# A change to a kernel

A Trainium2 kernel in Tile. Each change is traced through the code before it is run; then its result is given, and at the end why.

## The inputs

From the reference program:

~~~python
D_MODEL = 2048
BATCH = 1
SEQ = 1024
DEPTH = 1
DEC_BATCH = 8
DEC_SEQ = 16
PAST_LEN = 1024
CHUNK = 64
Q_BLOCK = 128
D_MIX = D_MODEL
D_POOL = D_MIX // 2
POOL_WINDOWS = (2, 4, 8, 16)
N_POOL_GROUPS = len(POOL_WINDOWS)
POOL_GROUP = D_POOL // N_POOL_GROUPS
POOL_HIST = max(POOL_WINDOWS) - 1
N_HEADS = 8
D_NOPE = 128
D_ROPE = 64
D_V = 128
D_MLA = N_HEADS * D_V
Q_RANK = D_MODEL // 4
KV_RANK = D_MODEL // 8
D_PLE = 256
ROPE_THETA = 10000.0
EPS = 1e-6
ATTN_SCALE = (D_NOPE + D_ROPE) ** -0.5
NEG_INF = -1e30
D_IN = 2 * D_POOL + Q_RANK + KV_RANK + D_ROPE + D_MLA
SPLIT_IDX = (D_POOL, 2 * D_POOL, 2 * D_POOL + Q_RANK, 2 * D_POOL + Q_RANK + KV_RANK,
             2 * D_POOL + Q_RANK + KV_RANK + D_ROPE)
kernel_name = 'hymba_pool_mla_streaming_step'
_drawn_inputs = setup_inputs
def setup_inputs(seed: int = 0) -> dict:
    key = jax.random.key(seed)
    ks = jax.random.split(key, 32)
    f32 = jnp.float32
    def nrm(k, shape, scale=1.0):
        return jax.random.normal(k, shape, f32) * scale
    def gain(k, n):
        return 1.0 + 0.1 * jax.random.normal(k, (DEPTH, n), f32)
    return {
        'x_prompt': nrm(ks[0], (BATCH, SEQ, D_MODEL)),
        'x_sample': nrm(ks[1], (DEC_BATCH, DEC_SEQ, D_MODEL)),
        'cache_ckv': nrm(ks[2], (DEPTH, DEC_BATCH, PAST_LEN, KV_RANK)),
        'cache_krope': nrm(ks[3], (DEPTH, DEC_BATCH, PAST_LEN, D_ROPE)),
        'state_pool': nrm(ks[4], (DEPTH, DEC_BATCH, POOL_HIST, D_POOL)),
        'p_prompt': nrm(ks[5], (DEPTH, BATCH, SEQ, D_PLE)),
        'p_sample': nrm(ks[6], (DEPTH, DEC_BATCH, DEC_SEQ, D_PLE)),
        'norm_g': gain(ks[7], D_MODEL),
        'w_in': nrm(ks[8], (DEPTH, D_MODEL, D_IN), D_MODEL ** -0.5),
        'q_norm_g': gain(ks[9], Q_RANK),
        'w_uq': nrm(ks[10], (DEPTH, Q_RANK, N_HEADS * (D_NOPE + D_ROPE)), Q_RANK ** -0.5),
        'kv_norm_g': gain(ks[11], KV_RANK),
        'w_ukv': nrm(ks[12], (DEPTH, KV_RANK, N_HEADS * (D_NOPE + D_V)), KV_RANK ** -0.5),
        'q_nope_g': gain(ks[13], D_NOPE),
        'q_rope_g': gain(ks[14], D_ROPE),
        'k_nope_g': gain(ks[15], D_NOPE),
        'k_rope_g': gain(ks[16], D_ROPE),
        'w_pool': nrm(ks[17], (DEPTH, N_POOL_GROUPS, POOL_GROUP, POOL_GROUP), POOL_GROUP ** -0.5),
        'pool_scale': gain(ks[18], D_POOL),
        'w_out': nrm(ks[19], (DEPTH, D_MIX, D_MODEL), D_MIX ** -0.5),
        'ple_norm_g': gain(ks[20], D_MODEL),
        'w_ple_gate': nrm(ks[21], (DEPTH, D_MODEL, D_MODEL), D_MODEL ** -0.5),
        'b_ple_gate': nrm(ks[22], (DEPTH, D_MODEL), 0.01),
        'w_ple': nrm(ks[23], (DEPTH, D_PLE, D_MODEL), D_PLE ** -0.5),
    }
def setup_inputs(seed=0):
    import zlib
    import numpy as np
    out = dict(_drawn_inputs(seed))
    spreads = {}
    factors = {'cache_ckv': 3.057,
     'cache_krope': 5.722,
     'q_norm_g': 8.0,
     'q_nope_g': 8.0,
     'q_rope_g': 8.0,
     'k_nope_g': 8.0,
     'ple_norm_g': 3.262,
     'b_ple_gate': 53.412}
    for name, (base, spread) in spreads.items():
        noise = np.random.default_rng([zlib.crc32(name.encode()), seed]).standard_normal(out[name].shape)
        drawn = base * np.exp(spread * noise) if base else spread * noise
        out[name] = __import__('jax').numpy.asarray(drawn.astype(out[name].dtype))
    for name, factor in factors.items():
        out[name] = (out[name] * factor).astype(out[name].dtype)
    return out
~~~

## The kernel

This version passes the check below. Parts that the changes do not touch are left out, as marked.

~~~python
from contextlib import ExitStack
import concourse.bass as bass
from concourse import mybir
F32 = mybir.dt.float32
F32R = mybir.dt.float32r
I32 = mybir.dt.int32
AF = mybir.ActivationFunctionType
ALU = mybir.AluOpType
AX = mybir.AxisListType
PSUM = bass.MemoryType.PSUM
DRAM = bass.MemoryType.DRAM
D = 2048
SEQ = 1024
NB = 8
NS = 16
NTOK = SEQ + NB * NS
P = 128
KT = D // P
TB = 384
NT = NTOK // TB
HIST = 15
H = 8
DN = 128
DR = 64
QR = 512
KVR = 256
EPS = 1e-6
SCALE = (DN + DR) ** -0.5
NEG = -1e30
RSQRT_SEED = 1597463007.0
WKC = 4
GAINS = (("norm_g", KT), ("ple_norm_g", KT), ("q_norm_g", 4), ("kv_norm_g", 2), ("b_ple_gate", KT), ("pool_scale", 8),
         ("q_nope_g", 1), ("k_nope_g", 1))
class K:
    def __init__(self, tc, io):
        self.tc, self.nc, self.io = tc, tc.nc, io
        self.n = 0
        self.queue = []
    def later(self, gen):
        if next(gen, self) is not self:
            self.queue.append(gen)
    def tick(self):
        self.queue = [g for g in self.queue if next(g, self) is not self]
    def name(self, s):
        self.n += 1
        return f"{s}_{self.n}"
    def t(self, pool, shape, tag, dt=F32, **kw):
        return pool.tile(shape, dt, tag=tag, name=self.name(tag), **kw)
    def split(self, hi, lo, src, scale=None, eng=None):
        nc = self.nc
        eng = eng or nc.vector
        if scale is None:
            nc.scalar.activation(hi, src, AF.Copy)
            eng.tensor_tensor(lo, src, hi, ALU.subtract)
        else:
            nc.scalar.activation(hi, src, AF.Copy, scale=scale)
            eng.scalar_tensor_tensor(lo, src, scale, hi, ALU.mult, ALU.subtract)
    def mm3(self, out, sh, sl, mh, ml, start, stop):
        mm = self.nc.tensor.matmul
        mm(out, sh, mh, start=start, stop=False)
        mm(out, sl, mh, start=False, stop=False)
        self.last = mm(out, sh, ml, start=False, stop=stop)
    def rsqrt(self, pool, y, v, tag):
        ve = self.nc.vector
        shape = list(y.shape)
        a = self.t(pool, shape, tag + "a")
        ve.tensor_scalar(y.bitcast(I32), v.bitcast(I32), -0.5, RSQRT_SEED, ALU.mult, ALU.add)
        for _ in range(3):
            ve.tensor_tensor(a[:], y, y, ALU.mult)
            ve.scalar_tensor_tensor(a[:], a[:], -0.5, v, ALU.mult, ALU.mult)
            ve.scalar_tensor_tensor(y, a[:], 1.5, y, ALU.add, ALU.mult)
    def spread(self, pool, ps, out, r):
        nc = self.nc
        n = r.shape[1]
        rb = self.t(pool, [P, n, P], "sq")
        nc.vector.tensor_copy(rb[:], r[:].unsqueeze(2).to_broadcast([P, n, P]))
        for j in range(n):
            nc.tensor.transpose(ps[:, j * P:(j + 1) * P], rb[:, j, :], self.ident[:])
        nc.scalar.activation(out[:], ps[:, :n * P], AF.Copy)
def load_w(k, wp, src, chunks=range(KT // WKC), scales=None, bufs=5):
    nc = k.nc
    out = {}
    for c in chunks:
        raw = k.t(wp, [P, WKC, P], "wraw", bufs=3)
        nc.sync.dma_start(raw[:], src[:, c * WKC:(c + 1) * WKC, :])
        hi = k.t(wp, [P, WKC, P], "wh", F32R, bufs=bufs)
        lo = k.t(wp, [P, WKC, P], "wl", F32R, bufs=bufs)
        if scales is None:
            k.split(hi[:], lo[:], raw[:])
        else:
            for j in range(WKC):
                kt = c * WKC + j
                k.split(hi[:, j, :], lo[:, j, :], raw[:, j, :], scales[:, kt:kt + 1])
        out[c] = (hi, lo)
    return out
def project(k, ps, w, xh, xl, kts=range(KT)):
    for i, kt in enumerate(kts):
        hi, lo = w[kt // WKC]
        j = kt % WKC
        k.mm3(ps, hi[:, j, :], lo[:, j, :], xh[:, i, :], xl[:, i, :], i == 0, i == len(kts) - 1)
def phase1(k, sc):
    tc, nc, io = k.tc, k.nc, k.io
    es, left = ExitStack(), ExitStack()
    ap = [left.enter_context(tc.tile_pool(name="p1a", bufs=1, reuse_waits="tile")),
          es.enter_context(tc.tile_pool(name="p1b", bufs=1, side="right", reuse_waits="tile"))]
    wp = es.enter_context(tc.tile_pool(name="p1w", bufs=1, side="right", reuse_waits="tile"))
    rp = es.enter_context(tc.tile_pool(name="p1r", bufs=1, side="right", reuse_waits="tile"))
    mp = es.enter_context(tc.tile_pool(name="p1m", bufs=1, space=PSUM, reuse_waits="tile"))
    xh, xl = zip(*[[k.t(ap[t > 0], [P, KT, TB], f"A{t}{x}", F32R) for x in "hl"] for t in range(NT)])
    R = [k.t(rp, [P, TB], f"R{t}") for t in range(NT)]
    def mm_bank():
        return k.t(mp, [P, 512], "mm", bufs=4)
    def aux_bank():
        return k.t(mp, [P, 512], "aux", bufs=2)
    cts = [("ckv", 20), ("ckv", 21), ("kr", 0)] + [("cq", 16 + i) for i in range(4)]
    cts += [("gp", 8 + i) for i in range(8)] + [("u", i) for i in range(8)]
    def weights(kind, ct):
        if kind != "kr":
            return load_w(k, wp, io["w_in"][ct])
        out = []
        for c in range(KT // WKC):
            raw = k.t(wp, [P, WKC, DR], "wraw", bufs=3)
            nc.sync.dma_start(raw[:], io["w_kr"][:, c * WKC:(c + 1) * WKC, :])
            hl = k.t(wp, [P, WKC, P], "wh", F32R, bufs=5)
            k.split(hl[:, :, :DR], hl[:, :, DR:], raw[:])
            out.append(hl)
        return out
    k.ones = k.t(k.cp, [P, P], "ones")
    nc.vector.memset(k.ones[:], 1.0)
    nc.scalar.activation(k.ones[:], k.ones[:], AF.Copy)
    w0 = {}
    with tc.tile_pool(name="p1x", bufs=1, side="right", reuse_waits="tile") as xp:
        for t in range(NT):
            for a, b in ([(0, 1), (1, 2)] if t == 0 else [(0, 2)]) + [(j, j + 2) for j in range(2, KT, 2)]:
                raw = k.t(xp, [P, 2, TB], "xraw", bufs=8)
                nc.sync.dma_start(raw[:, :b - a, :], io["xT"][t][:, a:b, :])
                if t == 0 and a % WKC == 0:
                    w0.update(load_w(k, wp, io["w_in"][cts[0][1]], [a // WKC]))
                if t == 0 and a == 0:
                    consts(k)
                for i in range(a, b):
                    k.split(xh[t][:, i, :], xl[t][:, i, :], raw[:, i - a, :], k.norm_g[:, i:i + 1])
    nc.sync.dma_start(k.ident[:], io["ident"])
    stats = [(k.t(rp, [P, 3, 4], f"part{t}"), k.t(rp, [P, 3], f"ssq{t}"), k.t(rp, [P, 3], f"inv{t}")) for t in range(NT)]
    def row_factor(xp, t, j):
        part, v, r = stats[t]
        for i in range(4):
            raw = k.t(xp, [P, D // 4], "xnat", bufs=3)
            nc.scalar.dma_start(raw[:], io["xN"][3 * t + j][:, i * D // 4:(i + 1) * D // 4])
            nc.scalar.activation(raw[:], raw[:], AF.Square, accum_out=part[:, j, i:i + 1])
        if j == 2:
            nc.vector.tensor_reduce(v[:], part[:], AX.X, ALU.add)
            nc.vector.tensor_scalar(v[:], v[:], 1.0 / D, EPS, ALU.mult, ALU.add)
            k.rsqrt(xp, r[:], v[:], "rs")
            yield
            yield
            yield
            k.spread(xp, aux_bank(), R[t], r)
    def latent_factor(lp, kind, t, acc):
        yield
        yield
        a = aux_bank()
        for j in range(3):
            nc.tensor.matmul(a[:, j:j + 1], acc[:, j * P:(j + 1) * P], k.ones[:, :1], start=True, stop=True)
        r = stats[t][2]
        v = k.t(lp, [P, 3], "lv")
        s = k.t(lp, [P, 3], "ls")
        nc.vector.tensor_tensor(v[:], r[:], r[:], ALU.mult)
        nc.vector.scalar_tensor_tensor(v[:], a[:, :3], 1.0 / (KVR if kind == "ckv" else QR), v[:], ALU.mult, ALU.mult)
        nc.vector.tensor_scalar_add(v[:], v[:], EPS)
        k.rsqrt(lp, s[:], v[:], "lrs")
        nc.vector.tensor_tensor(s[:], s[:], r[:], ALU.mult)
        yield
        yield
        out = k.t(lp, [P, TB], "srow")
        k.spread(lp, aux_bank(), out, s)
        nc.sync.dma_start(sc["s_" + kind][t][:], out[:])
    def gated(pool, kind, n, t, w):
        ps = mm_bank()
        project(k, ps[:, :TB], w, xh[t], xl[t])
        k.tick()
        ev = k.t(pool, [P, TB], "ev", bufs=3)
        nc.vector.tensor_tensor(ev[:], ps[:, :TB], R[t][:], ALU.mult)
        nc.scalar.activation(ev[:], ev[:], AF.Silu)
        nc.sync.dma_start(sc[kind][t][:, n, :], ev[:])
    with tc.tile_pool(name="p1c", bufs=1, side="right", reuse_waits="tile") as lp:
        kc = k.t(lp, [P, 9, DR], "kc")
        ks = k.t(lp, [P, 9, DR], "ks")
        rope_tables(k, lp, kc, ks, io["k_rope_g2"], 1.0)
        acc = {}
        for i, (kind, ct) in enumerate(cts[:7]):
            w, wn = (w0 if i == 0 else wn), weights(*cts[i + 1])
            for t in range(NT):
                ps = mm_bank()
                if kind == "kr":
                    for kt in range(KT):
                        st = w[kt // WKC][:, kt % WKC, :]
                        nc.tensor.matmul(ps[:, :TB], st, xh[t][:, kt, :], start=kt == 0, stop=False)
                        nc.tensor.matmul(ps[:, :TB], st, xl[t][:, kt, :], start=False, stop=kt == KT - 1)
                    k.tick()
                    k.later(rope_key(k, lp, aux_bank, ps, R[t], kc, ks, t, sc))
                    continue
                project(k, ps[:, :TB], w, xh[t], xl[t])
                k.tick()
                for j in range(6 * i + 2 * t, min(6 * i + 2 * t + 2, 9)):
                    k.later(row_factor(lp, *divmod(j, 3)))
                first = ct in (20, 16)
                last = ct in (21, 19)
                n = ct - (20 if kind == "ckv" else 16)
                ev = k.t(lp, [P, TB], "ev", bufs=3)
                nc.scalar.activation(ev[:], ps[:, :TB], AF.Copy)
                nc.sync.dma_start(sc[kind][t][:, n, :], ev[:])
                if first:
                    acc[t] = k.t(lp, [P, TB], f"acc{t}")
                    nc.vector.tensor_tensor(acc[t][:], ev[:], ev[:], ALU.mult)
                else:
                    sq = k.t(lp, [P, TB], "sq")
                    nc.vector.tensor_tensor(sq[:], ev[:], ev[:], ALU.mult)
                    nc.vector.tensor_tensor(acc[t][:], acc[t][:], sq[:], ALU.add)
                if last:
                    k.later(latent_factor(lp, kind, t, acc[t]))
        for i in range(2):
            w, wn = wn, weights(*cts[8 + i])
            for t in range(NT):
                gated(lp, "gp", i, t, w)
    with tc.tile_pool(name="p1p", bufs=1, side="right", reuse_waits="tile") as pp:
        inv = k.t(pp, [P, 16], "inv")
        nc.sync.dma_start(inv[:], io["inv_cnt"])
        pool = Pool(k, pp, aux_bank, inv, sc)
        late = None
        for i, (kind, ct) in enumerate(cts[9:]):
            w, wn = wn, weights(*(cts[10 + i] if 10 + i < len(cts) else ("gm", 22)))
            for t in range(NT):
# ... lines 234 to 238 left out
                if late:
                    pool.mix(*late)
                    late = None
                if ct % 2 == 0 and t == 0:
                    pool.weights(ct // 2)
                pool.tile(ct, t, ps, R[t])
                late = (ct // 2, t) if ct % 2 else None
        w, wn = wn, weights("gm", 23)
        for t in range(NT):
            gated(pp, "gm", 0, t, w)
            if t == 0:
                pool.mix(*late)
    gp = es.enter_context(tc.tile_pool(name="p1g", bufs=1, side="right", reuse_waits="tile"))
    for i in range(1, 8):
        w, wn = wn, weights("gm", 23 + i) if i < 7 else None
        for t in range(NT):
            gated(gp, "gm", i, t, w)
            if i == 7 and t == 0:
                left.close()
                yield
    es.close()
    yield
def rope_tables(k, pool, tcos, tsin, gain2, scale):
    nc, io = k.nc, k.io
    g = k.t(pool, [P, 2, DR], "ropeg")
    nc.sync.dma_start(g[:], gain2.partition_broadcast(P))
    nc.sync.dma_start(tcos[:], io["rope_cos"])
    nc.sync.dma_start(tsin[:], io["rope_sin"])
    for tab, i in ((tcos, 0), (tsin, 1)):
        gb = g[:, i:i + 1, :].to_broadcast([P, 9, DR])
        nc.vector.scalar_tensor_tensor(tab[:], tab[:], float(scale), gb, ALU.mult, ALU.mult)
def rotate(k, out, xn, tmp, c, s, eng):
    h = DR // 2
    eng.tensor_tensor(tmp[..., :h], xn[..., h:], s[..., :h], ALU.mult)
    eng.tensor_tensor(tmp[..., h:], xn[..., :h], s[..., h:], ALU.mult)
    eng.tensor_tensor(xn, xn, c, ALU.mult)
    eng.tensor_tensor(out, xn, tmp, ALU.add)
def rope_key(k, lp, aux_bank, ps, R, kc, ks, t, sc):
    nc = k.nc
    x = k.t(lp, [P, TB], "ev", bufs=3)
    nc.vector.tensor_tensor(x[:], ps[:, :TB], R[:], ALU.mult)
    yield
    a = aux_bank()
    av = a[:, :TB].rearrange("p (j c) -> p j c", j=3)
    for j in range(3):
        nc.tensor.transpose(av[:, j, :], x[:, j * P:(j + 1) * P], k.ident[:])
    hl = k.t(lp, [P, 3, P], "krhl")
    nc.scalar.activation(hl[:], av, AF.Copy)
    kr = k.t(lp, [P, 3, DR], "kr")
    nc.vector.tensor_tensor(kr[:], hl[:, :, :DR], hl[:, :, DR:], ALU.add)
    tmp = k.t(lp, [P, 3, DR], "krt")
    nc.vector.tensor_tensor(tmp[:], kr[:], kr[:], ALU.mult)
    v = k.t(lp, [P, 3], "krv")
    r = k.t(lp, [P, 3], "krr")
    nc.vector.tensor_reduce(v[:], tmp[:], AX.X, ALU.add)
    nc.vector.tensor_scalar(v[:], v[:], 1.0 / DR, EPS, ALU.mult, ALU.add)
    k.rsqrt(lp, r[:], v[:], "krs")
    nc.vector.tensor_tensor(kr[:], kr[:], r[:].unsqueeze(2).to_broadcast([P, 3, DR]), ALU.mult)
    o = k.t(lp, [P, 3, 2, DR], "kro")
    sl = slice(3 * t, 3 * t + 3)
    rotate(k, o[:, :, 0, :], kr[:], tmp[:], kc[:, sl, :], ks[:, sl, :], nc.vector)
    nc.vector.tensor_copy(o[:, :, 1, :], o[:, :, 0, :])
    nc.sync.dma_start(k.io["krope"][:, sl, :], o[:, :, 0, :])
    yield
    yield
    b = aux_bank()
    for j in range(3):
        nc.tensor.transpose(b[:, j * P:(j + 1) * P], o[:, j, :, :].rearrange("p a c -> p (a c)"), k.ident[:])
    e = k.t(lp, [P, TB], "ev", bufs=3)
    nc.scalar.activation(e[:], b[:, :TB], AF.Copy)
    nc.sync.dma_start(sc["krT2"][t][:], e[:])
class Pool:
    def __init__(self, k, pp, aux_bank, inv, sc):
        self.k, self.pp, self.aux, self.inv, self.sc = k, pp, aux_bank, inv, sc
        self.d = {}
        self.prev = None
    def weights(self, g):
        k, pp = self.k, self.pp
        raw = k.t(pp, [P, 2, 256], "pwraw")
        k.nc.sync.dma_start(raw[:], k.io["w_pool"][g])
        self.wh = k.t(pp, [P, 2, 256], "pwh", F32R)
        self.wl = k.t(pp, [P, 2, 256], "pwl", F32R)
        k.split(self.wh[:], self.wl[:], raw[:])
    def window(self, u, n, out, w, lead=()):
        k, pp, nc = self.k, self.pp, self.k.nc
        L = n + HIST
        shape = [P] + list(lead) + [L]
        cur = u
        step = 1
        i = 0
        while step < w:
            nxt = k.t(pp, shape, f"s{i % 2}")
            a = 2 * step - 1
            nc.gpsimd.tensor_tensor(nxt[..., a:L], cur[..., a:L], cur[..., a - step:L - step], ALU.add)
            cur = nxt
            step *= 2
# ... lines 335 to 337 left out
    def tile(self, ct, t, ps, R):
        k, pp, nc, io, sc = self.k, self.pp, self.k.nc, self.k.io, self.sc
# ... lines 340 to 345 left out
        if t == 0:
            nc.gpsimd.memset(u[:, :HIST], 0.0)
        else:
            nc.gpsimd.tensor_copy(u[:, :HIST], self.prev[:, TB:TB + HIST])
        self.prev = u
        nc.vector.tensor_tensor(u[:, HIST:], ps[:, :n], R[:, :n], ALU.mult)
# ... lines 352 to 365 left out
    def mix(self, g, t):
        k, pp, nc, sc = self.k, self.pp, self.k.nc, self.sc
# ... lines 368 to 373 left out
        for o in range(2):
            n = 2 * g + o
            gate = k.t(pp, [P, TB], "ev", bufs=3)
            nc.sync.dma_start(gate[:], sc["gp"][t][:, n, :])
            ps = self.aux()
            sl = slice(o * P, (o + 1) * P)
            for c in range(2):
# ... lines 381 to 383 left out
def consts(k):
    nc, io, cp = k.nc, k.io, k.cp
    n = io["gains"].shape[1]
    g = k.t(cp, [P, n], "gains")
    nc.sync.dma_start(g[:], io["gains"])
    o = 0
    for nm, w in GAINS:
        setattr(k, nm, g[:, o:o + w])
        o += w
    k.ident = k.t(cp, [P, P], "ident")
class Embed:
    def __init__(self, k, es, sc, banks, bufs=2):
        self.k, self.sc, self.banks, self.bufs = k, sc, banks, bufs
        self.at = None
        self.pl = es.enter_context(k.tc.tile_pool(name="p5a", bufs=1, side="right", reuse_waits="tile"))
        self.pp = es.enter_context(k.tc.tile_pool(name="p5p", bufs=1, space=PSUM, reuse_waits="tile"))
    def block(self, t, cts=range(KT), bank=None):
        k, nc, io, pl = self.k, self.k.nc, self.k.io, self.pl
# ... lines 402 to 421 left out
class Shared:
    def __init__(self, k):
        self.left = ExitStack()
        pl = self.left.enter_context(k.tc.tile_pool(name="mid", bufs=1, reuse_waits="tile"))
        self.wkh = k.t(pl, [P, 2, H * DN], "wkh", F32R)
        self.wkl = k.t(pl, [P, 2, H * DN], "wkl", F32R)
    def late(self, k, es):
        pr = es.enter_context(k.tc.tile_pool(name="midr", bufs=1, side="right", reuse_waits="tile"))
        NQ = H * NS
        self.qp = k.t(pr, [P, 2, NB, NQ], "qp")
        self.qr = k.t(pr, [P, NB, NQ], "qr")
        self.lnew = k.t(pr, [P, NB, NQ], "lnew")
        self.cnw = [k.t(pr, [P, KVR + 2], f"cnw{x}", F32R) for x in "hl"]
        for tl, v in zip(self.cnw, (1.0, 0.0)):
            k.nc.scalar.activation(tl[:, KVR:], k.ones[:, :2], AF.Copy, scale=v)
def phase2(k, sc, sh, fill):
    tc, nc, io = k.tc, k.nc, k.io
    NQ = H * NS
    es = ExitStack()
    pl = es.enter_context(tc.tile_pool(name="p2a", bufs=1, reuse_waits="tile"))
    def bank(tag):
        return k.t(pp, [P, 512], tag, bufs=5 if tag == "pb" else 2)
    def raw_w(shape, src):
        raw = k.t(pl, shape, "raw", bufs=2)
        nc.sync.dma_start(raw[:], src)
        return raw
    def latent(nm, j, n, g, sfx="", bufs=2):
        t, cols = blk(j)
        pool = pl if nm == "ckv" and not sfx else pq
        raw = k.t(pool, [P, n, P], "raw" + nm + sfx, bufs=bufs if nm == "ckv" else 1)
        s = k.t(pl, [P, P], "srow", bufs=2)
        nc.sync.dma_start(raw[:], sc[nm][t][:, :, cols])
        nc.sync.dma_start(s[:], sc["s_" + nm][t][:, cols])
        for i in range(n):
            nc.vector.scalar_tensor_tensor(raw[:, i, :], raw[:, i, :], g[:, i:i + 1], s[:], ALU.mult, ALU.mult)
        hi = k.t(pool, [P, n, P], nm + "h" + sfx, F32R, bufs=bufs)
        lo = k.t(pool, [P, n, P], nm + "l" + sfx, F32R, bufs=bufs)
        k.split(hi[:], lo[:], raw[:])
        if nm == "ckv":
            nc.sync.dma_start(io["ckvT"][t][:, :, cols], raw[:])
        return hi, lo, raw
    wk = (sh.wkh, sh.wkl)
    wv = (k.t(pl, [P, 2, H * DN], "wvh", F32R), k.t(pl, [P, 2, H * DN], "wvl", F32R))
    def load_kv(c):
        sl = slice((c % 2) * 512, (c % 2 + 1) * 512)
        w = (wk, wv)[c // 2]
        k.split(w[0][:, :, sl], w[1][:, :, sl], raw_w([P, 2, 512], io["w_kv"][:, :, c * 512:(c + 1) * 512])[:])
# ... lines 469 to 475 left out
    def inv_norms(*xs):
        v = k.t(pw, [P, len(xs), H], f"v{len(xs)}", bufs=2)
        r = k.t(pw, [P, len(xs), H], f"r{len(xs)}", bufs=2)
        for i, x in enumerate(xs):
            dim = x.shape[2]
            sq = k.t(pw, [P, H, dim], "sq")
            if dim == DN:
# ... lines 483 to 490 left out
    def halves(x, r):
        for c in range(2):
            hs = slice(4 * c, 4 * c + 4)
            nc.vector.tensor_tensor(x[:, hs, :], x[:, hs, :], r[:, hs, :], ALU.mult)
    def keys(j):
        ch, cl, _ = ckv[j]
        kn = k.t(pw, [P, H, DN], "kn")
        vv = k.t(pw, [P, H, DN], "vv")
        for c in range(4):
            ps = bank("pb")
            w = (wk, wv)[c // 2]
            sl = slice((c % 2) * 512, (c % 2 + 1) * 512)
            for rt in range(2):
                k.mm3(ps[:], ch[:, rt, :], cl[:, rt, :], w[0][:, rt, sl], w[1][:, rt, sl], rt == 0, rt == 1)
            hs = slice(4 * (c % 2), 4 * (c % 2) + 4)
            src = ps[:].rearrange("p (h d) -> p h d", h=4)
            if c < 2:
                nc.scalar.activation(kn[:, hs, :], src, AF.Copy)
            else:
                nc.scalar.activation(vv[:, hs, :], src, AF.Copy)
        nc.sync.dma_start(sc["v"][:, :, j, :].rearrange("h p d -> p h d"), vv[:])
        r, = inv_norms(kn[:])
        halves(kn[:], r)
        return j, kn
    def keys_out(j, kn):
        kT = k.t(pw, [P, H, P], "T", bufs=2)
        for c in range(2):
            a = bank("pt")
            for i in range(4):
                nc.tensor.transpose(a[:, i * P:(i + 1) * P], kn[:, 4 * c + i, :], k.ident[:])
            nc.scalar.activation(kT[:, 4 * c:4 * c + 4, :], a[:].rearrange("p (h d) -> p h d", h=4), AF.Copy)
        nc.sync.dma_start(sc["kT"][:, :, j * P:(j + 1) * P].rearrange("h p q -> p h q"), kT[:])
    def queries(j):
        ch, cl, _ = cq[j]
# ... lines 525 to 538 left out
    def queries_out(j, qn):
        pos = slice(j * P, (j + 1) * P)
        qT = k.t(pw, [P, H, P], "T", bufs=2)
        for c in range(2):
            a = bank("pt")
            for i in range(4):
                nc.tensor.transpose(a[:, i * P:(i + 1) * P], qn[:, 4 * c + i, :DN], k.ident[:])
            nc.scalar.activation(qT[:, 4 * c:4 * c + 4, :], a[:].rearrange("p (h d) -> p h d", h=4), AF.Copy, scale=gqk[:])
        if j < 8:
            nc.sync.dma_start(sc["qT"][:, :, pos].rearrange("h p q -> p h q"), qT[:])
        return qT
    def rotary_out(j, qr):
        pos = slice(j * P, (j + 1) * P)
        rT = k.t(pw, [P, 4, P], "rT")
        a = bank("pt")
        for i in range(4):
            nc.tensor.transpose(a[:, i * P:(i + 1) * P], qr[:, 2 * i:2 * i + 2, :].rearrange("p h d -> p (h d)"), k.ident[:])
        nc.vector.tensor_copy(rT[:], a[:].rearrange("p (h d) -> p h d", h=4))
        nc.sync.dma_start(sc["qrT"][:, :, pos].rearrange("(a h) p q -> (h p) a q", h=2), rT[:])
    def hl(tag, shape, src):
        hi, lo = k.t(pw, shape, tag + "h", F32R), k.t(pw, shape, tag + "l", F32R)
        k.split(hi[:], lo[:], src)
        return hi, lo
    def latent_queries(g, q):
        w = hl("sw", [P, 4, KVR], raw_w([P, 4, KVR], io["w_kT"][:, 4 * g:4 * g + 4, :])[:])
        for rt in range(2):
            ps = k.t(pp, [P, 4, P], "pb", bufs=5)
            rs = slice(rt * P, (rt + 1) * P)
            for i in range(4):
                k.mm3(ps[:, i, :], w[0][:, i, rs], w[1][:, i, rs], q[0][:, i, :], q[1][:, i, :], True, True)
            for i in range(4):
                hs = slice((4 * g + i) * NS, (4 * g + i + 1) * NS)
                nc.vector.tensor_copy(sh.qp[:, rt, :, hs], ps[:, i, :].rearrange("p (b s) -> p b s", b=NB))
    def own_keys(c8):
# ... lines 573 to 578 left out
        k.split(sh.cnw[0][:, :KVR], sh.cnw[1][:, :KVR], a[:, :KVR])
        kraw = raw_w([P, P], sc["krT2"][NT - 1][:, TB - P:])
        kst = k.t(pw, [P, P], "kst", F32R)
        nc.scalar.activation(kst[:], kraw[:], AF.Copy)
        nc.vector.tensor_tensor(kst[DR:, :], kraw[DR:, :], kst[DR:, :], ALU.subtract)
        v = k.t(pw, [P, H], "v1", bufs=2)
        r = k.t(pw, [P, H], "r1", bufs=2)
        for c in range(2):
            ps = bank("pb")
            sl = slice(c * 512, (c + 1) * 512)
            for rt in range(2):
                k.mm3(ps[:], ch[:, rt, :], cl[:, rt, :], wk[0][:, rt, sl], wk[1][:, rt, sl], rt == 0, rt == 1)
            sq = k.t(pw, [P, 4, DN], "sq")
            nc.scalar.activation(sq[:], ps[:].rearrange("p (h d) -> p h d", h=4), AF.Square)
            nc.vector.tensor_reduce(v[:, 4 * c:4 * c + 4], sq[:], AX.X, ALU.add)
        nc.vector.tensor_scalar(v[:], v[:], 1.0 / DN, EPS, ALU.mult, ALU.add)
        k.rsqrt(pw, r[:], v[:], "rs")
        for c in range(2):
            bs = slice(4 * c, 4 * c + 4)
            q = hl("sw", [P, 2, 4, NQ], sh.qp[:, :, bs, :])
            qr = hl("sq", [P, 4 * NQ], sh.qr[:, bs, :].rearrange("p b q -> p (b q)"))
            ps, ro = bank("pb"), bank("pb")
            for rt in range(2):
# ... lines 602 to 605 left out
            for i in range(4):
                nc.vector.tensor_tensor(sh.lnew[:, 4 * c + i, :].rearrange("p (h s) -> p h s", s=NS),
                                        ps[:, i * NQ:(i + 1) * NQ].rearrange("p (h s) -> p h s", s=NS),
                                        r[:].unsqueeze(2).to_broadcast([P, H, NS]), ALU.mult)
            lv = sh.lnew[:, bs, :].rearrange("p b q -> p (b q)")
            nc.vector.tensor_tensor(lv, lv, ro[:], ALU.add)
        nc.vector.tensor_tensor(sh.lnew[:], sh.lnew[:], mask[:].unsqueeze(2).to_broadcast([P, NB, NQ]), ALU.add)
    def rotary8():
        raw = k.t(pl, [P, H, P], "raw", bufs=2)
        for i in range(2):
            nc.sync.dma_start(raw[i * DR:(i + 1) * DR], sc["qrT"][:, :, SEQ:].rearrange("h p q -> p h q"))
        for h in range(H):
            nc.gpsimd.tensor_copy(sh.qr[:, :, h * NS:(h + 1) * NS], raw[:, h, :].rearrange("p (b s) -> p b s", b=NB))
    yield
    pp = es.enter_context(tc.tile_pool(name="p2p", bufs=1, space=PSUM, reuse_waits="tile"))
    pq = es.enter_context(tc.tile_pool(name="p2c", bufs=1, reuse_waits="tile"))
    pw = es.enter_context(tc.tile_pool(name="p2b", bufs=1, reuse_waits="tile"))
# ... lines 623 to 632 left out
    def key_steps(j):
        kp = keys(j)
        yield
        keys_out(*kp)
    def query_steps(j):
        _, qn, qr = queries(j)
        yield
        yield
        qT = queries_out(j, qn)
        if j == 8:
            q8.extend(hl(("sq", "q8")[g], [P, 4, P], qT[:, 4 * g:4 * g + 4, :]) for g in range(2))
        yield
        yield
        rotary_out(j, qr)
        if j == 8:
            rotary8()
    def run(gen):
        k.tick()
        k.later(gen)
# ... lines 652 to 660 left out
    for j in range(2, 8):
# ... lines 662 to 667 left out
        run(query_steps(j))
    yield
    while k.queue:
        k.tick()
    es.close()
    yield
def out_units(k, pl, pp, wp, sc):
    nc, io = k.nc, k.io
    mix = [(k.t(pl, [P, 8, TB], f"M{t}h", F32R), k.t(pl, [P, 8, TB], f"M{t}l", F32R)) for t in range(NT)]
    def fill(t, cs):
        for c in cs:
            raw = k.t(pl, [P, TB], "mraw", bufs=6)
            nc.sync.dma_start(raw[:], sc["mixp"][t][:, c, :])
            k.split(mix[t][0][:, c, :], mix[t][1][:, c, :], raw[:], eng=(nc.gpsimd, nc.vector)[c % 2])
    state = {"last": False}
    def units():
        w = load_w(k, wp, io["w_out"][0], range(2), bufs=4)
        for ct in range(KT):
            wn = load_w(k, wp, io["w_out"][ct + 1], range(2), bufs=4) if ct + 1 < KT else None
            for t in range(NT):
# ... lines 688 to 692 left out
                nc.sync.dma_start(sc["hp"][t][:, ct, :], h[:])
                yield
            w = wn
    return fill, units(), state
def attend_prompt(k, sc):
    tc, nc, io = k.tc, k.nc, k.io
    es, left = ExitStack(), ExitStack()
    pl = left.enter_context(tc.tile_pool(name="p3a", bufs=1, reuse_waits="tile"))
    HW = 512
    krh = k.t(pl, [P, SEQ], "krh", F32R)
    krl = k.t(pl, [P, SEQ], "krl", F32R)
    def rope_keys():
        for t in range(NT):
            n = min(TB, SEQ - t * TB)
            raw = k.t(pl, [P, HW], "raw", bufs=4)
            nc.sync.dma_start(raw[:, :n], sc["krT2"][t][:, :n])
            sl = slice(t * TB, t * TB + n)
            k.split(krh[:, sl], krl[:, sl], raw[:, :n], eng=nc.gpsimd)
    def load(h, f):
        cols = slice(f * HW, (f + 1) * HW)
        eng = nc.gpsimd
        def pair(tag, src, shape):
            raw = k.t(pl, shape, "raw", bufs=4)
            nc.sync.dma_start(raw[:], src)
            hi = k.t(pl, shape, tag + "h", F32R, bufs=3)
            lo = k.t(pl, shape, tag + "l", F32R, bufs=3)
            k.split(hi[:], lo[:], raw[:], eng=eng)
            return hi, lo
        q = pair("q", sc["qT"][h][:, cols], [P, HW])
        kk = pair("k", sc["kT"][h][:, cols], [P, HW])
        raw = k.t(pl, [P, HW], "raw", bufs=4)
        for i in range(2):
            nc.sync.dma_start(raw[i * DR:(i + 1) * DR, :], sc["qrT"][h][:, cols])
        st = k.t(pl, [P, HW], "stk", F32R, bufs=3)
        nc.scalar.activation(st[:], raw[:], AF.Copy)
        eng.tensor_tensor(st[DR:, :], raw[DR:, :], st[DR:, :], ALU.subtract)
        v = pair("v", sc["v"][h][:, f * 4:(f + 1) * 4, :], [P, 4, DN])
        return q, kk, st, v
    class Head:
        def __init__(self, h, first):
            self.h = h
            self.parts = [first]
            self.pts = {}
            self.gate = k.t(wl, [P, SEQ], "gate")
            self.out = k.t(wl, [P, SEQ], "out")
            for t in range(NT):
                n = min(TB, SEQ - t * TB)
                nc.sync.dma_start(self.gate[:, t * TB:t * TB + n], sc["gm"][t][:, h, :n])
# ... lines 741 to 761 left out
        def turn(self, j, e):
            qq = slice((j % 2) * P, (j % 2 + 1) * P)
            for c in range(0, j + 1, 4):
                n = min(4, j + 1 - c)
                if (j // 2, c) not in self.pts:
                    self.pts[j // 2, c] = [k.t(wl, [P, 4, 256], f"pt{x}", F32R, bufs=3) for x in "hl"]
                pth, ptl = self.pts[j // 2, c]
                tp = k.t(pp, [P, 4, P], "t", bufs=2)
                for x in range(n):
                    nc.tensor.transpose(tp[:, x, :], e[:, (c + x) * P:(c + x + 1) * P], k.ident[:])
                nc.scalar.activation(pth[:, :n, qq], tp[:, :n, :], AF.Copy)
                nc.vector.tensor_tensor(ptl[:, :n, qq], tp[:, :n, :], pth[:, :n, qq], ALU.subtract)
# ... lines 774 to 789 left out
    rope_keys()
    yield
    wp = es.enter_context(tc.tile_pool(name="w", bufs=1, side="right", reuse_waits="tile"))
    fs = ExitStack()
    fp = fs.enter_context(tc.tile_pool(name="p3f", bufs=1, side="right", reuse_waits="tile"))
    pp = fs.enter_context(tc.tile_pool(name="p3p", bufs=1, space=PSUM, reuse_waits="tile"))
    wl = left.enter_context(tc.tile_pool(name="p3b", bufs=1, reuse_waits="tile"))
# ... lines 797 to 817 left out
    left.close()
    yield wp
    state["last"] = True
    for _ in units:
        pass
    fs.close()
    yield
    es.close()
    yield
def blk(j):
    t, o = divmod(j, TB // P)
    return t, slice(o * P, (o + 1) * P)
def attend_samples(k, sc, sh, between, fill):
    tc, nc, io = k.tc, k.nc, k.io
    es = ExitStack()
    bp = es.enter_context(tc.tile_pool(name="p4w", bufs=1, side="right", reuse_waits="tile"))
    kp = tc.tile_pool(name="p4k", bufs=1, reuse_waits="tile")
    kb = kp.__enter__()
    pp = es.enter_context(tc.tile_pool(name="p4p", bufs=1, space=PSUM, reuse_waits="tile"))
    NQ = H * NS
    NK = 9
    HK = 4
    KW = 448
    wkh, wkl, qp, qr, lnew, cnw = sh.wkh, sh.wkl, sh.qp, sh.qr, sh.lnew, sh.cnw
    def heads(a):
        return a.rearrange("p (h s) -> p h s", s=NS)
    def queries(b):
        m = m3[b % 2]
        k.split(m[0][:, :, P:], m[1][:, :, P:], qp[:, :, b, :])
        qhl = k.t(kb, [P, 2 * NQ], "qhl", F32R, bufs=2)
        k.split(qhl[:, :NQ], qhl[:, NQ:], qr[:, b, :])
        return m, qhl
    def keys(b, f):
        cols = slice(f * HK * P, (f + 1) * HK * P)
        raw = k.t(kb, [P, 2, HK * P], "raw", bufs=2)
        nc.sync.dma_start(raw[:], io["cache_T"][b][:, :, cols])
        ch = k.t(kb, [P, 2, HK * P], "ch", F32R, bufs=3)
        cl = k.t(kb, [P, 2, HK * P], "cl", F32R, bufs=3)
        k.split(ch[:], cl[:], raw[:], eng=nc.gpsimd if b + f else nc.vector)
        kraw = k.t(kb, [P, HK * P], "kraw", bufs=2)
        for i in range(2):
            nc.sync.dma_start(kraw[i * DR:(i + 1) * DR, :], io["cache_krT"][b][:, cols])
        ks = k.t(kb, [P, HK * P], "ks", F32R, bufs=2)
        nc.scalar.activation(ks[:], kraw[:], AF.Copy)
        nc.vector.tensor_tensor(ks[DR:, :], kraw[DR:, :], ks[DR:, :], ALU.subtract)
        return ch, cl, ks
    def scores(b, f, l, q, ch, cl, ks):
        m, qhl = q
        v = k.t(kb, [P, HK, H], "v", bufs=2)
        ls = k.t(bp, [P, HK, 3 * NQ], "ls", bufs=2)
        for j in range(HK):
            c = slice(j * P, (j + 1) * P)
            ps = k.t(pp, [P, 3, 512], "k", bufs=2)
            for g in range(3):
                n = KW if g < 2 else P + NQ
                for rt in range(2):
                    if g < 2:
                        mh, ml = wkh[:, rt, g * KW:(g + 1) * KW], wkl[:, rt, g * KW:(g + 1) * KW]
                    else:
                        mh, ml = m[0][:, rt, :], m[1][:, rt, :]
                    k.mm3(ps[:, g, :n], ch[:, rt, c], cl[:, rt, c], mh, ml, rt == 0, rt == 1)
            sh.last = nc.tensor.matmul(ps[:, 2, 2 * P:], ks[:, c], qhl[:], start=True, stop=True)
            sq = k.t(kb, [P, H * DN], "sq", bufs=2)
            nc.scalar.activation(sq[:, :2 * KW].rearrange("p (g c) -> p g c", g=2), ps[:, :2, :KW], AF.Square)
            nc.scalar.activation(sq[:, 2 * KW:], ps[:, 2, :P], AF.Square)
            nc.vector.tensor_reduce(v[:, j, :], sq[:].rearrange("p (h d) -> p h d", h=H), AX.X, ALU.add)
            nc.scalar.activation(ls[:, j, :], ps[:, 2, P:], AF.Copy)
        r = k.t(kb, [P, HK, H], "r", bufs=2)
        nc.vector.tensor_scalar(v[:], v[:], 1.0 / DN, EPS, ALU.mult, ALU.add)
        k.rsqrt(kb, r[:], v[:], "rs")
        for j in range(HK):
            nc.vector.tensor_tensor(heads(l[:, f * HK + j, :]), heads(ls[:, j, :NQ]),
                                    r[:, j, :].unsqueeze(2).to_broadcast([P, H, NS]), ALU.mult)
        lv = l[:, f * HK:(f + 1) * HK, :]
        eng = nc.vector if b == NB - 1 and f else nc.gpsimd
        eng.tensor_tensor(lv, lv, ls[:, :, NQ:2 * NQ], ALU.add)
        eng.tensor_tensor(lv, lv, ls[:, :, 2 * NQ:], ALU.add)
    def weigh(b, l):
        ns = []
        for f in range(2):
            raw = k.t(bp, [P, HK, KVR], "raw", bufs=2)
            nc.sync.dma_start(raw[:], io["cache_n"][b][:, f * HK:(f + 1) * HK, :])
            n = cn[(2 * b + f) % 3]
            k.split(n[0][:, :, :KVR], n[1][:, :, :KVR], raw[:], eng=nc.gpsimd)
            ns.append(n)
        mx = k.t(bp, [P, NQ], "mx")
        nc.vector.tensor_reduce(mx[:], l[:].rearrange("p k q -> p q k"), AX.X, ALU.max)
        a = k.t(pp, [P, P], "aux")
        nc.tensor.transpose(a[:], mx[:], k.ident[:])
        m = k.t(bp, [P, 1], "m")
        nc.vector.tensor_reduce(m[:], a[:], AX.X, ALU.max)
        mb = k.t(bp, [P, P], "mb")
        nc.vector.tensor_copy(mb[:], m[:].to_broadcast([P, P]))
        a = k.t(pp, [P, 1, P], "aux")
        nc.tensor.transpose(a[:, 0, :], mb[:], k.ident[:])
        eh = k.t(bp, [P, NK, NQ], "eh", F32R)
        el = k.t(bp, [P, NK, NQ], "el", F32R)
        for c in range(0, NK, 3):
            lc = l[:, c:c + 3, :]
            nc.vector.tensor_tensor(lc, lc, a[:].to_broadcast([P, 3, NQ]), ALU.subtract)
            nc.scalar.activation(lc, lc, AF.Exp)
            k.split(eh[:, c:c + 3, :], el[:, c:c + 3, :], lc)
        o = k.t(pp, [P, KVR + 2], "aux")
        for j in range(NK):
            mh, ml = [x[:, j % HK, :] for x in ns[j // HK]] if j < 8 else [x[:] for x in cnw]
# ... lines 923 to 925 left out
        on = k.t(bp, [P, KVR], "on")
        nc.vector.tensor_scalar_mul(on[:], o[:, :KVR], rs[:])
        a = k.t(pp, [P, 2, P], "aux")
        for rt in range(2):
            nc.tensor.transpose(a[:, rt, :], on[:, rt * P:(rt + 1) * P], k.ident[:])
# ... lines 931 to 943 left out
    for b in range(NB):
# ... lines 945 to 950 left out
        between(b)
        nc.gpsimd.tensor_copy(l[:, 8, :], lnew[:, b, :])
        pend = (b, l)
    kp.__exit__(None, None, None)
    yield
    weigh(*pend)
    with tc.issue_after(sh.last.ins):
# ... lines 958 to 961 left out
        raw = k.t(bp, [P, 2, 2 * DN], "raw", bufs=2)
# ... lines 963 to 966 left out
        ps = k.t(pp, [P, 3, 512], "k", bufs=2)[:, 0, :2 * P].rearrange("p (a q) -> p a q", a=2)
# ... lines 968 to 978 left out
    es.close()
    yield
def phase5(k, sc, wp):
    tc, nc, io = k.tc, k.nc, k.io
    es = ExitStack()
    ep = es.enter_context(tc.tile_pool(name="p6e", bufs=1, reuse_waits="tile"))
    ms = ExitStack()
    mp = ms.enter_context(tc.tile_pool(name="p6m", bufs=1, reuse_waits="tile"))
    def bank():
        return k.t(pp, [P, 512], "mm", bufs=7)
    def ev():
        return k.t(ep, [P, TB], "ev", bufs=5)
    def block(pool, t, tag, n):
        return k.t(pool, [P, n, TB], f"{tag}{t}h", F32R), k.t(pool, [P, n, TB], f"{tag}{t}l", F32R)
    def fill(b, c, src):
        raw = ev()
        nc.sync.dma_start(raw[:], src)
        k.split(b[0][:, c, :], b[1][:, c, :], raw[:])
    mix = [block(mp, t, "M", KT // 2) for t in range(NT)]
    for t in range(NT):
        for c in range(KT // 2):
            fill(mix[t], c, sc["mixm"][t][:, c, :])
    yield
    pp = es.enter_context(tc.tile_pool(name="p6p", bufs=1, space=PSUM, reuse_waits="tile"))
    ap = es.enter_context(tc.tile_pool(name="p6a", bufs=1, side="right", reuse_waits="tile"))
    res = [block(ap, t, "A", KT) for t in range(NT - 1)]
    acc = [k.t(ep, [P, TB], f"R{t}") for t in range(NT)]
    half = range(KT // 2, KT)
    def w_out(ct):
        return load_w(k, wp, io["w_out"][ct], (2, 3), bufs=4)
    def w_gate(ct):
        return load_w(k, wp, io["w_ple_gate"][ct], scales=k.ple_norm_g, bufs=4)
    w = w_out(0)
    for ct in range(KT):
        wn = w_out(ct + 1) if ct + 1 < KT else None
        for t in range(NT):
            ps = bank()
            project(k, ps[:, :TB], w, *mix[t], half)
            h = ev()
            nc.sync.dma_start(h[:], sc["hp"][t][:, ct, :])
            nc.vector.tensor_tensor(h[:], ps[:, :TB], h[:], ALU.add)
            if t < NT - 1:
                k.split(res[t][0][:, ct, :], res[t][1][:, ct, :], h[:])
            else:
                nc.sync.dma_start(sc["h"][:, ct, :], h[:])
            if ct == 0:
                nc.scalar.activation(acc[t][:], h[:], AF.Square)
            else:
                sq = k.t(ep, [P, TB], "sq")
                nc.scalar.activation(sq[:], h[:], AF.Square)
                nc.gpsimd.tensor_tensor(acc[t][:], acc[t][:], sq[:], ALU.add)
        w = wn
    ms.close()
    w = w_gate(0)
    lp = es.enter_context(tc.tile_pool(name="p6l", bufs=1, reuse_waits="tile"))
    res.append(block(lp, NT - 1, "A", KT))
    for c in range(KT):
        fill(res[-1], c, sc["h"][:, c, :])
    R = acc
    for t in range(NT):
        a = k.t(pp, [P, 512], "aux")
        for j in range(3):
            nc.tensor.matmul(a[:, j:j + 1], acc[t][:, j * P:(j + 1) * P], k.ones[:, :1], start=True, stop=True)
        v = k.t(ep, [P, 3], "v", bufs=2)
        r = k.t(ep, [P, 3], "r", bufs=2)
        nc.vector.tensor_scalar(v[:], a[:, :3], 1.0 / D, EPS, ALU.mult, ALU.add)
        k.rsqrt(ep, r[:], v[:], "rs")
        k.spread(ep, k.t(pp, [P, 512], "aux"), R[t], r)
    for ct in range(KT):
        wn = w_gate(ct + 1) if ct + 1 < KT else None
        for t in range(NT):
            hi, lo = res[t]
            ps = bank()
            project(k, ps[:, :TB], w, hi, lo)
            e, g = ev(), ev()
            nc.sync.dma_start(e[:], sc["ple"][t][:, ct, :])
            h = ev()
            nc.gpsimd.tensor_tensor(h[:], hi[:, ct, :], lo[:, ct, :], ALU.add)
            nc.vector.tensor_tensor(g[:], ps[:, :TB], R[t][:], ALU.mult)
            nc.scalar.activation(g[:], g[:], AF.Sigmoid, bias=k.b_ple_gate[:, ct:ct + 1])
            nc.vector.tensor_tensor(g[:], g[:], e[:], ALU.mult)
            nc.vector.tensor_tensor(g[:], g[:], h[:], ALU.add)
            nc.sync.dma_start(io["yT"][ct][:, t, :], g[:])
        w = wn
    es.close()
    yield
def scratch(dp, k):
    sc = {}
    for n, w in (("ckv", 2), ("cq", 4), ("gp", 8), ("gm", 8), ("mixp", 8), ("mixm", 8), ("hp", KT), ("ple", KT)):
        sc[n] = [k.t(dp, [P, w, TB], f"{n}{t}") for t in range(NT)]
    for n in ("s_ckv", "s_cq", "krT2"):
        sc[n] = [k.t(dp, [P, TB], f"{n}{t}") for t in range(NT)]
    sc["h"] = k.t(dp, [P, KT, TB], "h2")
    sc["kT"] = k.t(dp, [H, DN, SEQ], "kT")
    sc["v"] = k.t(dp, [H, P, 8, DN], "v")
    sc["qT"] = k.t(dp, [H, DN, SEQ], "qT")
    sc["qrT"] = k.t(dp, [H, DR, NTOK], "qrT")
    return sc
def layer(tc, io):
    k = K(tc, io)
    with tc.tile_pool(name="dram", bufs=1, space=DRAM) as dp, tc.tile_pool(name="const", bufs=1) as cp:
# ... lines 1080 to 1093 left out
            def between(b):
                if b == 0:
                    embed.block(1, range(8, 16))
# ... lines 1097 to 1108 left out
def layouts(np, i):
# ... lines 1110 to 1119 left out
    def tiles(a):
        r, n = a.shape
        return c(a.reshape(r // P, P, n // P, P).transpose(2, 1, 0, 3))
    def cols(a):
        return c(a.reshape(-1, P).T)
    o["w_in"] = tiles(wn)
# ... lines 1126 to 1131 left out
    o["w_pool"] = c(i["w_pool"][0].reshape(4, 2, P, 256).transpose(0, 2, 1, 3))
    o["gains"] = np.concatenate([cols(i[n]) for n, _ in GAINS], axis=1)
    for n in ("q_rope_g", "k_rope_g"):
        g = i[n][0]
# ... lines 1136 to 1138 left out
    o["cache_n"] = c(ck.reshape(NB, 8, P, KVR).transpose(0, 2, 1, 3))
    o["cache_T"] = c(ck.reshape(NB, 1024, 2, P).transpose(0, 3, 2, 1))
    o["cache_krT"] = c(i["cache_krope"][0].transpose(0, 2, 1))
    o["ident"] = np.eye(P, dtype=np.float32)
    pos = np.concatenate([np.arange(SEQ), np.tile(np.arange(1024, 1024 + NS), NB)]).astype(np.float32)
# ... lines 1144 to 1148 left out
    o["inv_cnt"] = np.tile(np.float32(1) / np.arange(1, 17, dtype=np.float32), (P, 1))
# ... lines 1150 to 1152 left out
_OUTS = {"yT": (KT, P, NT, TB), "ckvT": (NT, P, 2, TB), "krope": (P, 9, DR), "npool": (8, P, 9, HIST)}
def results(np, r):
    c = np.ascontiguousarray
    y = r["yT"].transpose(2, 3, 0, 1).reshape(NTOK, D)
    ckv = r["ckvT"].transpose(0, 3, 2, 1).reshape(NTOK, KVR)
    kr = r["krope"].transpose(1, 0, 2).reshape(NTOK, DR)
    pool = r["npool"].transpose(2, 3, 0, 1).reshape(9, HIST, 8 * P)
    return (c(y[:SEQ].reshape(1, SEQ, D)), c(y[SEQ:].reshape(NB, NS, D)),
            c(ckv[:SEQ].reshape(1, 1, SEQ, KVR)), c(kr[:SEQ].reshape(1, 1, SEQ, DR)), c(pool[:1].reshape(1, 1, HIST, 8 * P)),
            c(ckv[SEQ:].reshape(1, NB, NS, KVR)), c(kr[SEQ:].reshape(1, NB, NS, DR)),
            c(pool[1:].reshape(1, NB, HIST, 8 * P)))
def kernel(**inputs):
    import numpy as np
# ... lines 1166 to 1170 left out
    io = {n: nc.dram_tensor(n, a.shape, F32, kind="ExternalInput").ap() for n, a in arrays.items()}
    for n, s in _OUTS.items():
        io[n] = nc.dram_tensor(n, s, F32, kind="ExternalOutput").ap()
# ... lines 1174 to 1178 left out
~~~

## The check

Each version is built for the chip and then run in the instruction-level simulator with its race detector on. The run must end, and the outputs must be finite and agree with the reference within bounds. A version can fail by a data race, a semaphore race, a deadlock, NaN or inf, wrong values, a read of memory that it has not written, or a refusal by the build. The simulator fills memory that was never written with NaN and refuses most reads of bytes that still belong to an earlier tile. Tile gives a tile its slot at its first write; tiles of one tag take their slots in the order in which the code first writes them, while other ready work may be reordered; a deadlock over slots is found when the kernel is built. The race detector takes semaphore waits and drains, with what follows from them, as order. Queue order serves between TensorE's matmuls and transposes, except in the row-tile case below; on another engine it does not order a compute instruction's write after an earlier compute instruction's read, whatever the distance. It also counts as data races, when nothing orders them, two engines on one PSUM bank and 32-partition quadrant, reads included; two matmuls from different row tiles of one tiling mode into one bank and quadrant; and two Pool instructions in which different Q7 cores both read or both write the same 16 partitions, the cores being counted from each operand's start partition. A wait on an engine's compute instruction covers its earlier compute instructions. Most reads of SBUF or PSUM bytes last written under another tensor's name are refused, padding included.

## Change 1, to the kernel above

~~~diff
--- before.py
+++ after.py
@@ -69,11 +69,14 @@
             ve.tensor_tensor(a[:], y, y, ALU.mult)
             ve.scalar_tensor_tensor(a[:], a[:], -0.5, v, ALU.mult, ALU.mult)
             ve.scalar_tensor_tensor(y, a[:], 1.5, y, ALU.add, ALU.mult)
-    def spread(self, pool, ps, out, r):
+    def widen(self, pool, r, bufs=1):
+        n = r.shape[1]
+        rb = self.t(pool, [P, n, P], "wide", bufs=bufs)
+        self.nc.vector.tensor_copy(rb[:], r[:].unsqueeze(2).to_broadcast([P, n, P]))
+        return rb
+    def spread(self, ps, out, rb):
         nc = self.nc
-        n = r.shape[1]
-        rb = self.t(pool, [P, n, P], "sq")
-        nc.vector.tensor_copy(rb[:], r[:].unsqueeze(2).to_broadcast([P, n, P]))
+        n = rb.shape[1]
         for j in range(n):
             nc.tensor.transpose(ps[:, j * P:(j + 1) * P], rb[:, j, :], self.ident[:])
         nc.scalar.activation(out[:], ps[:, :n * P], AF.Copy)
@@ -145,17 +148,17 @@
     def row_factor(xp, t, j):
         part, v, r = stats[t]
         for i in range(4):
-            raw = k.t(xp, [P, D // 4], "xnat", bufs=3)
+            raw = k.t(xp, [P, D // 4], "xnat", bufs=2)
             nc.scalar.dma_start(raw[:], io["xN"][3 * t + j][:, i * D // 4:(i + 1) * D // 4])
             nc.scalar.activation(raw[:], raw[:], AF.Square, accum_out=part[:, j, i:i + 1])
         if j == 2:
             nc.vector.tensor_reduce(v[:], part[:], AX.X, ALU.add)
             nc.vector.tensor_scalar(v[:], v[:], 1.0 / D, EPS, ALU.mult, ALU.add)
             k.rsqrt(xp, r[:], v[:], "rs")
-            yield
-            yield
-            yield
-            k.spread(xp, aux_bank(), R[t], r)
+            rb = k.widen(xp, r, 3)
+            for _ in range(4):
+                yield
+            k.spread(aux_bank(), R[t], rb)
     def latent_factor(lp, kind, t, acc):
         yield
         yield
@@ -170,10 +173,12 @@
         nc.vector.tensor_scalar_add(v[:], v[:], EPS)
         k.rsqrt(lp, s[:], v[:], "lrs")
         nc.vector.tensor_tensor(s[:], s[:], r[:], ALU.mult)
+        rb = k.widen(lp, s, 3)
+        yield
         yield
         yield
         out = k.t(lp, [P, TB], "srow")
-        k.spread(lp, aux_bank(), out, s)
+        k.spread(aux_bank(), out, rb)
         nc.sync.dma_start(sc["s_" + kind][t][:], out[:])
     def gated(pool, kind, n, t, w):
         ps = mm_bank()
@@ -849,14 +854,15 @@
         return m, qhl
     def keys(b, f):
         cols = slice(f * HK * P, (f + 1) * HK * P)
+        eng = nc.sync if b + f else nc.gpsimd
         raw = k.t(kb, [P, 2, HK * P], "raw", bufs=2)
-        nc.sync.dma_start(raw[:], io["cache_T"][b][:, :, cols])
+        eng.dma_start(raw[:], io["cache_T"][b][:, :, cols])
         ch = k.t(kb, [P, 2, HK * P], "ch", F32R, bufs=3)
         cl = k.t(kb, [P, 2, HK * P], "cl", F32R, bufs=3)
         k.split(ch[:], cl[:], raw[:], eng=nc.gpsimd if b + f else nc.vector)
         kraw = k.t(kb, [P, HK * P], "kraw", bufs=2)
         for i in range(2):
-            nc.sync.dma_start(kraw[i * DR:(i + 1) * DR, :], io["cache_krT"][b][:, cols])
+            eng.dma_start(kraw[i * DR:(i + 1) * DR, :], io["cache_krT"][b][:, cols])
         ks = k.t(kb, [P, HK * P], "ks", F32R, bufs=2)
         nc.scalar.activation(ks[:], kraw[:], AF.Copy)
         nc.vector.tensor_tensor(ks[DR:, :], kraw[DR:, :], ks[DR:, :], ALU.subtract)
@@ -1043,7 +1049,7 @@
         r = k.t(ep, [P, 3], "r", bufs=2)
         nc.vector.tensor_scalar(v[:], a[:, :3], 1.0 / D, EPS, ALU.mult, ALU.add)
         k.rsqrt(ep, r[:], v[:], "rs")
-        k.spread(ep, k.t(pp, [P, 512], "aux"), R[t], r)
+        k.spread(k.t(pp, [P, 512], "aux"), R[t], k.widen(ep, r))
     for ct in range(KT):
         wn = w_gate(ct + 1) if ct + 1 < KT else None
         for t in range(NT):
~~~

### Trace

1. The diff, hunk by hunk.
   - `spread` loses its pool argument and its copy. A new `widen` makes `rb`, [P,3,P], under tag "wide" instead of "sq".
   - `row_factor`: "xnat" goes from 3 slots to 2; `widen(xp, r, 3)` comes before the yields, and three yields become four.
   - `latent_factor`: `widen(lp, s, 3)` is added, and two yields become three before `spread`.
   - `keys`: the first call (b=0, f=0) issues its three loads from `nc.gpsimd`.
   - `phase5`: `k.widen(ep, r)`, one slot of "wide" in pool `ep`.

2. Clock of the generators. Each (i, t) step of the loop over `cts[:7]` does one `k.tick()`, then the `later` calls. Steps are numbered s = 3i + t: ckv 20 is s0-2, ckv 21 is s3-5, kr is s6-8, cq is s9-20, and the two gp columns are s21-26. `range(6 * i + 2 * t, min(..., 9))` gives j=2 at s1, j=5 at s2 and j=8 at s4. The other j values finish at once and are not queued. At s1, row 0 runs to its first yield, `widen` included. Ticks s2, s3 and s4 reach yields two to four, and tick s5 runs `spread`. Row 1 widens at s2 and spreads at s6; row 2 widens at s4 and spreads at s8.

3. Is `R[t]` still written before it is read? The first reader is `rope_key`, `nc.vector.tensor_tensor(x[:], ps[:, :TB], R[:], ALU.mult)`, at s6, s7 and s8 for t=0, 1, 2. R0 is written in tick s5 and R1 in tick s6, both earlier. R2 is written in tick s8 itself, and in the kr branch `k.tick()` stands directly before `k.later(rope_key(...))`. So the write precedes the read by one line, and Tile records the dependency. A fifth yield would have broken it; four does not.

4. Latent factors. For ckv, `later` runs at s3, s4 and s5. The first yield is immediate, and the next tick reaches the second. Bodies and widens therefore fall at s5, s6 and s7, and spreads at s8, s9 and s10. The factor `r = stats[t][2]` was computed at s1, s2 and s4, before those bodies. For cq, `later` runs at s18-20, widens at s20-22 and spreads at s23-25. The last tick inside `lp` is s26 (gp column 1, t=2), so every spread is traced before `lp` closes.

5. Slots of "wide". The widens in order are W0 (row 0, s1-s5), W1 (row 1, s2-s6), W2 (row 2, s4-s8), W3 (lat 0, s5-s8), W4 (lat 1, s6-s9) and W5 (lat 2, s7-s10). In tick s5 row 0 is queued ahead of lat 0, so W0 is read before W3 is written. In tick s6 row 1 comes ahead of lat 1, so W4 has a slot. At s7, W2, W3 and W4 are all unread: W5 is a fourth tile on three slots, traced before any of their transposes. Does that make a cycle?

6. W5's `tensor_copy` must wait for a release whose transposes are traced in tick s8. There lat 0 (queued at s3) spreads W3, then row 2 spreads W2. Their needs are followed as if each engine kept strict code order.
   - PE before them: lat 2's ones matmuls at s7, `rope_key` 0's transposes, and the s8 kr matmuls. The last use weights loaded a column earlier, plus xh/xl long since split. Their "mm" bank is the one from s4, emptied by ScalarE.
   - "aux", two slots in code order: lat 2's `a`, `rope_key` 0's `a`, lat 0's bank, row 2's bank. Lat 2's `a` is released by the `scalar_tensor_tensor` that precedes W5's copy. `rope_key` 0's `a` is released by a ScalarE copy into "krhl", its first use.
   - `rope_key` 0's `x` is a VectorE write at s6, before W5.

   None of this depends on W5. Lat 0's transposes release W3, row 2's need in addition only the ScalarE copy just named, and either release lets W5 run. W5's only reader is lat 2's spread at s10. It is a stall on one slot with no cycle, whether the slot comes from W2 or W3.

7. The remaining reuse in lat 1 and lat 2: "lv" and "ls" have one slot. Lat 2's `s` needs lat 1's `s` released, whose last reader is now W4's copy; W4 needs W1, spread in tick s6. That closes. "srow" is rewritten at s8, s9 and s10, each after the previous DMA out. "sq" now holds only squares. The cq widens W6 to W8 find W3 to W5 read by s10.

8. "xnat" on two slots: the load and the Square both go out from ScalarE, and load i waits for Square i−2, issued earlier on that engine. The read of a slot before its refill is covered by Tile's wait. Nothing circular.

9. Space while `p1c` is open, in bytes per partition. `p1a` 49152; `p1b` 98304; `p1w` 6144+10240+10240 = 26624; `R` 4608. `p1c`: kc and ks 4608, ropeg 512, xnat 4096, ev 4608, acc 4608, sq 1536, wide 4608, srow 1536, krhl 1536, kr and krt 1536, kro 1536, together 30720. Gains, ident and ones come to 1280. The sum is 210688. Nine stats tiles and seven small ones add at most 2048 at 128 B each, giving 212736. The Trainium skill gives about 208 KiB usable on trn2. It fits narrowly; `layer` is partly left out, so another constant tile there cannot be counted.

10. Space in `phase5`: `ep` is ev 7680, R 4608, sq 1536, wide 1536 = 15360. `mp` is 73728, `ap` 98304, `w` 22528, constants 1280. The sum is 211200, plus five tags of small tiles below 1024. This fits before `ms.close()`, and afterwards the 49152 of `p6l` replaces 73728. Growth is 1536.

11. `widen(ep, r)` with one slot: each t writes "wide", transposes it, then the next t waits on those transposes, traced earlier. `R[t]` is `acc[t]`, whose matmul reads come before the spread overwrites it.

12. The Pool-issued loads: `raw` and `kraw` are plain fp32 into SBUF, without cast or transpose, and the Trainium skill lets GpSimd issue simple DMAs. Descriptors are few: 2 KiB runs, two per partition for `raw`. `split` for b+f=0 stays on ScalarE and VectorE, and Tile gives the waits. `ks` reads both 64-partition halves, each written by its own DMA. VectorE can delay descriptor generation through the shared port, which costs time and leaves order intact.

13. Legality: `rb` is fp32 in SBUF, written whole by VectorE, and transposed with the fp32 `ident` into one bank (1536 B) as before. `rb.shape[1]` is 3, and `ps[:, :n * P]` is 384 columns, matching `out`.

14. Weighing: the riskiest new access is W5's copy, the fourth "wide" tile on three slots, closed by lat 0's and row 2's spreads in tick s8, which wait on nothing behind it. Next is R2, closed by `k.tick()` standing before `k.later(rope_key(...))`. The tight `p1c` sum is the residual risk. The forecast is that the version passes.

Verdict before the run: it passes the check (chance of passing: 84 in 100).

### Result

The version passed the check.

## Why change 1 passed

A near version deadlocked:

~~~text
DeadlockException: Deadlock detected!
Tile ev_205_960 (needed by I-961, InstTensorTensor from kernel.py::285) is waiting for a slot of tag 'ev' of pool 'p1c' (bufs=3); all of that tag's slots are held by ev_166_704, ev_175_786, ev_184_869.
Tile sq_167_707 (needed by I-708, InstTensorTensor from kernel.py::224) is waiting for a slot of tag 'sq' of pool 'p1c' (bufs=1); all of that tag's slots are held by sq_146_604.
Tile lv_201_941 (needed by I-943, InstTensorTensor from kernel.py::172) is waiting for a slot of tag 'lv' of pool 'p1c' (bufs=1); all of that tag's slots are held by lv_180_850.
[cut]
~~~

From that version to this one:

~~~diff
--- before.py
+++ after.py
@@ -37,5 +37,4 @@
         self.n = 0
         self.queue = []
-        self.wide = 1
     def later(self, gen):
         if next(gen, self) is not self:
@@ -71,7 +70,7 @@
             ve.scalar_tensor_tensor(a[:], a[:], -0.5, v, ALU.mult, ALU.mult)
             ve.scalar_tensor_tensor(y, a[:], 1.5, y, ALU.add, ALU.mult)
-    def widen(self, pool, r):
+    def widen(self, pool, r, bufs=1):
         n = r.shape[1]
-        rb = self.t(pool, [P, n, P], "sq", bufs=self.wide)
+        rb = self.t(pool, [P, n, P], "wide", bufs=bufs)
         self.nc.vector.tensor_copy(rb[:], r[:].unsqueeze(2).to_broadcast([P, n, P]))
         return rb
@@ -150,5 +149,5 @@
         part, v, r = stats[t]
         for i in range(4):
-            raw = k.t(xp, [P, D // 4], "xnat", bufs=3)
+            raw = k.t(xp, [P, D // 4], "xnat", bufs=2)
             nc.scalar.dma_start(raw[:], io["xN"][3 * t + j][:, i * D // 4:(i + 1) * D // 4])
             nc.scalar.activation(raw[:], raw[:], AF.Square, accum_out=part[:, j, i:i + 1])
@@ -157,5 +156,5 @@
             nc.vector.tensor_scalar(v[:], v[:], 1.0 / D, EPS, ALU.mult, ALU.add)
             k.rsqrt(xp, r[:], v[:], "rs")
-            rb = k.widen(xp, r)
+            rb = k.widen(xp, r, 3)
             for _ in range(4):
                 yield
@@ -175,5 +174,5 @@
         k.rsqrt(lp, s[:], v[:], "lrs")
         nc.vector.tensor_tensor(s[:], s[:], r[:], ALU.mult)
-        rb = k.widen(lp, s)
+        rb = k.widen(lp, s, 3)
         yield
         yield
~~~

A row's widened tile is now written in one step and transposed four ticks later, so its slot stays held while other steps are traced. The repair takes those tiles out of the squares' tag and gives them three slots, and the run does not tell which of the two was needed: `"wide", bufs=bufs`, called with 3.

The near version took "sq" from one slot. By the order of the `k.t` calls, `sq_146` is row 1's widened tile (s2), and `ev_166` and `sq_167` belong to the first square of ckv 21 (s3). The message has `sq_167` waiting for `sq_146`.

The closing links are likely, since the message is cut. `sq_146` is freed by row 1's transposes in tick s6. Their "aux" bank comes, in code order, after lat 0's `a`, whose matmul needs `acc[0]`, which needs `sq_167`. That `lv_180` (lat 0) is still held, with `lv_201` waiting, fits lat 0 being stuck at that matmul.

The deciding rule is given with the check: tiles of one tag are first written in code order. In the passing version W0 to W5 wait only for earlier widened tiles' transposes, and squares wait only for squares. In the kernel before the change, `spread` copied and transposed in one call, so no "sq" tile was held across a `yield`.

The trace in hindsight. The forecast was right. Steps 5 and 6 decided it: six widened tiles on three slots, W5 freed by spreads in tick s8 that need nothing behind it. Step 7's "“sq” now holds only squares" names the separation that the near version lacked, though without following that risk.

Step 10 is false in "five tags of small tiles": `v`, `r` and `rsa` are three tags with five slots. Its 211200 recounts correctly, as does step 9's 212736.

Steps 9 and 10 rested partly on `layer`, left out. The pass settles that the build found space and no cycle over W5; a chip run is not run.

To carry over. When a change moves a tile's write several yields ahead of its read, check every other user of that tag traced in between, and whether the late reader's own inputs or banks depend on them.
